# A change to a kernel

A Trainium2 kernel in raw Bass. Each change is traced through the code before it is run; then its result is given, and at the end why.

## The inputs

From the reference program:

~~~python
D_MODEL = 1024
BATCH = 1
SEQ = 256
DEPTH = 2
CTX_LEN = 256
GRID_W = 64
HEAD_DIM = 64
NA_WIDTH = D_MODEL // 2
NA_HEADS = NA_WIDTH // HEAD_DIM
NA_WIN_ROWS = 8
NA_WIN_COLS = 16
NA_QCB = 16
NA_KCB = 32
RW_WIDTH = D_MODEL // 4
RW_HEADS = RW_WIDTH // HEAD_DIM
RW_DECAY_RANK = 64
RW_A_RANK = 64
RW_GATE_RANK = 128
RW_LORA = RW_DECAY_RANK + RW_A_RANK + RW_GATE_RANK
RW_IN = 3 * RW_WIDTH + 2 * RW_LORA
RW_GN_EPS = 64e-5
CV_WIDTH = D_MODEL // 4
CV_CONV_LEN = 31
MIX_WIDTH = NA_WIDTH + RW_WIDTH + CV_WIDTH
IN_WIDTH = 3 * NA_WIDTH + RW_IN + 2 * CV_WIDTH
D_FF = 2816
N_EXPERTS = 8
TOP_K = 2
D_FF_EXPERT = 3584
MOE_BLOCK = 128
N_DENSE_LAYERS = (DEPTH + 1) // 2
N_MOE_LAYERS = DEPTH // 2
RMS_EPS = 1e-6
LN_EPS = 1e-5
D_MIX = D_MODEL
N_Q_HEADS = 8
N_KV_HEADS = 2
GQA_GROUP = N_Q_HEADS // N_KV_HEADS
ATTN_W = N_Q_HEADS * HEAD_DIM
KV_W = N_KV_HEADS * HEAD_DIM
N_SG_HEADS = 4
SG_W = N_SG_HEADS * HEAD_DIM
SG_CHUNK = 128
N_CONV_GROUPS = 4
CONV_K = 3
Q_BLOCK = 128
def setup_inputs(seed=0):
    out = dict(first_inputs(seed))
    for name, value in second_inputs(seed + 1).items():
        if name != "x":
            out[name + "_2"] = value
    return out
def setup_inputs(seed=0):
    import zlib
    import numpy as np
    out = dict(_drawn_inputs(seed))
    spreads = {}
    factors = {'norm1_g': 4.32,
     'na_rpb': 8.0,
     'rw_w2': 3.552,
     'rw_k_k': 3.847,
     'rw_k_a': 3.358,
     'rw_gn_g': 5.64,
     'rw_gn_b': 5.291,
     'cv_dw_b': 4.106,
     'cv_ln_g': 8.0,
     'cv_ln_b': 6.199,
     'norm1_g_2': 3.796,
     'q_norm_g_2': 86.993,
     'k_norm_g_2': 83.574,
     'sg_norm_g_2': 45.24,
     'norm2_g_2': 19.362,
     'norm2_g': 3.282,
     'sg_b_2': 4.489}
    for name, (base, spread) in spreads.items():
        noise = np.random.default_rng([zlib.crc32(name.encode()), seed]).standard_normal(out[name].shape)
        drawn = base * np.exp(spread * noise) if base else spread * noise
        out[name] = jnp.asarray(drawn.astype(out[name].dtype))
    for name, factor in factors.items():
        out[name] = (out[name] * factor).astype(out[name].dtype)
    return out
~~~

## The kernel

This version passes the check below. Parts that the changes do not touch are left out, as marked.

~~~python
from contextlib import ExitStack
import numpy as np
import concourse.bass as bass
from concourse import mybir
F32 = mybir.dt.float32
F32R = mybir.dt.float32r
ACT = mybir.ActivationFunctionType
ALU = mybir.AluOpType
AX = mybir.AxisListType
P = 128
D = 1024
KT = D // P
CTX, LAT = 256, 256
T = CTX + LAT
DH = 64
DEPTH = 2
NA_H, NA_W = 8, 512
RW_W, RW_IN = 256, 1280
CV_TAPS, CV_PAD = 31, 15
D_FF, D_FFE, N_EXP = 2816, 3584, 8
# ... lines 21 to 23 left out
RING = 6
CH = 64
NCH = T // CH
NEG = -1.0e30
FF_UNITS, FFE_UNITS = D_FF // UNIT, D_FFE // UNIT
# ... lines 29 to 47 left out
CON = {}
# ... lines 49 to 54 left out
    CON[_name] = (_at, _at + _n)
    _at += _n
CON_COLS = _at
EPS_RMS, EPS_LN, EPS_GN, EPS_KK = 0, 1, 2, 3
# ... lines 59 to 61 left out
        lo, hi = CON[name]
# ... lines 63 to 73 left out
    two = lambda f, b: [f, f, b, b]
# ... lines 75 to 81 left out
    axis, half, freq = f // 32, (f % 32) // 16, f % 16
    inv = (1.0 / (10000.0 ** (np.arange(16, dtype=np.float32) * np.float32(2.0) / np.float32(32)))).astype(np.float32)
    tok = np.arange(LAT)
# ... lines 85 to 96 left out
    lo, _ = CON["eps"]
    for at, v in ((EPS_RMS, 1e-6), (EPS_LN, 1e-5), (EPS_GN, 64e-5), (EPS_KK, 1e-12)):
# ... lines 99 to 110 left out
    def one(self, name):
        assert self.names[self.i] == name, (self.names[self.i], name)
        self.i += 1
        return self.s.one()
    def at(self, name):
        return self.s.at(self.names.index(name) + 1)
# ... lines 117 to 119 left out
    def one(self, times=1):
        self.m += times
        return 1
    def at(self, k):
        return max(self.n + k, 0) if isinstance(k, int) else k + self.n
def build(nc, parts, xt_in, ct_in, con_in, par1_in, par2_in, lora_in, gate2_in, router_in, bias_in,
          sgw_in, sgb_in, out):
    ctx = ExitStack()
    sb = lambda name, cols: ctx.enter_context(nc.sbuf_tensor(name, [P, cols], F32))
    sems = {}
    def S(name):
        if name not in sems:
            sems[name] = Signal(ctx.enter_context(nc.semaphore(name)))
        return sems[name]
# ... lines 134 to 137 left out
    con = sb("constants", CON_COLS)
# ... lines 139 to 146 left out
    banks = ctx.enter_context(nc.psum_tensor("banks", [P, 8 * 512], F32))
# ... lines 148 to 152 left out
    v3 = lambda a, n: a.rearrange("p (a b) -> p a b", a=n)
    xT, hT, mixT = (v3(b[:, :], KT) for b in (x_buf, h_buf, mix_buf))
    bank = lambda i: banks[:, i * 512:(i + 1) * 512]
    C = lambda name: con[:, CON[name][0]:CON[name][1]]
    Q1 = lambda l, name, i: par1[l][:, P1[name][0] + i:P1[name][0] + i + 1]
    Q2 = lambda l, name, i: par2[l][:, P2[name][0] + i:P2[name][0] + i + 1]
    eps = lambda i: con[:, CON["eps"][0] + i:CON["eps"][0] + i + 1]
# ... lines 160 to 163 left out
        def __init__(self, at=0, buf=None, size=ARENA):
            self.at, self.buf, self.size = at, buf or arena, size
        def take(self, cols, n=None):
            a = self.buf[:, self.at:self.at + cols]
            self.at += cols
            assert self.at <= self.size, self.at
            return v3(a, n) if n else a
        def take_split(self, cols, n=None):
# ... lines 172 to 174 left out
    block = ctx.enter_context(nc.Block())
    loaded = [S(f"part_loaded_{i}") for i in range(RING)]
    used = S("parts_used")
    stream = {"put": 0, "got": 0, "skew": 0, "ahead": 0}
# ... lines 179 to 187 left out
        def _(pe):
            meet(pe)
        @block.scalar
        def _(act):
            meet(act)
        @block.vector
        def _(dve):
            meet(dve)
        @block.gpsimd
        def _(pool):
            meet(pool)
# ... lines 199 to 202 left out
        for _ in range(count):
# ... lines 204 to 222 left out
    def split_high(act, high, n, m, i=None, times=1):
        goal, depth = 16 * (n // RING + 1), high.shape[1]
# ... lines 225 to 230 left out
    def split_low(dve, high, n, m, i=None, times=1):
        goal = m + 1 - stream["ahead"]
        dve.wait_ge(w_high.h, w_high.at(goal) if i is None else w_high.at(i * RING + goal))
        dve.tensor_tensor(low_slots[:, n % RING, :], slots[:, n % RING, :], high[:, m % high.shape[1], :].bitcast(F32),
                          ALU.subtract).then_inc(w_low.h, w_low.one(times))
    def take_split_part(pe, high, n, m, i=None):
        goal = m + 1 - stream["ahead"]
        pe.wait_ge(w_low.h, w_low.at(goal) if i is None else w_low.at(i * RING + goal))
        return high[:, m % high.shape[1], :], low_slots[:, n % RING, :]
    AHEAD = 2
    class Ahead:
        def __init__(self, high, taken, split_here, shared=False):
# ... lines 243 to 250 left out
        def split_low(self, dve):
            for j in range(AHEAD):
                n = self.first + j
                dve.wait_ge(w_high.h, w_high.at(self.here + j + 1))
                dve.tensor_tensor(low_slots[:, n % RING, :], slots[:, n % RING, :], self.high[:, j, :].bitcast(F32),
                                  ALU.subtract).then_inc(w_low.h, w_low.one())
    halves_of = {"h": (hT, v3(mix_split[:, :], KT), v3(h_split[:, :], KT)),
                 "mix": (mixT, v3(h_split[:, :], KT), v3(mix_split[:, :], KT))}
    t_high, t_low = S("tokens_high"), S("tokens_low")
# ... lines 260 to 269 left out
        def square(self, act, k, cols=None, last=True):
# ... lines 271 to 276 left out
        def sum(self, pe, k, before=0):
            pe.wait_ge(self.squared.h, self.squared.at(before + k + 1))
            mm = pe.matmul(bank(MEAN)[:, 0:self.hi - self.lo], C("mean_d"), self.sq[:, k, :], start=k == 0, stop=k == KT - 1)
            if k == KT - 1:
                mm.then_inc(self.mean.h, self.mean.one())
    class Normed:
        def __init__(self, stat, cols, gain, shift, nth=0):
# ... lines 284 to 324 left out
        def on_act(self, act):
            if not self.nth:
                self.take_root(act)
            for k in range(KT):
                self.high(act, k)
        def on_dve(self, dve):
            self.invert(dve)
            for k in range(KT + 1):
                if k < KT:
                    self.scale(dve, k, hT)
                if k:
                    self.low(dve, k - 1)
# ... lines 337 to 339 left out
        def on_act(self, act):
            plain, high, _ = halves_of[self.which]
            for k in range(KT):
                act.activation(high[:, k, self.cols[0]:self.cols[1]], plain[:, k, self.cols[0]:self.cols[1]], ACT.Copy)\
                    .then_inc(t_high.h, t_high.one())
        def on_dve(self, dve):
            plain, high, low = halves_of[self.which]
            for k in range(KT):
                dve.wait_ge(t_high.h, t_high.at(k + 1))
                dve.tensor_tensor(low[:, k, self.cols[0]:self.cols[1]], plain[:, k, self.cols[0]:self.cols[1]],
                                  high[:, k, self.cols[0]:self.cols[1]].bitcast(F32), ALU.subtract).then_inc(t_low.h, t_low.one())
# ... lines 351 to 354 left out
            self.n, self.first = len(self.tiles) // 2, stream["got"]
# ... lines 356 to 358 left out
        def turn(self, pe, m):
            for j in range(2):
                at = 256 + 2 * (4 * m + j)
                o = bank(7)[:, at:at + 8].rearrange("p (w s) -> p w s", w=2)[:, :, 0:2]
                mm = pe.matmul(o, self.rows[:, m % 2, j * P:(j + 1) * P], C("fold"), start=True, stop=True)
            return mm
# ... lines 365 to 410 left out
        ahead = Ahead(next_high, 0, 0)
        @block.sync
        def _(sp):
            load_parts(sp, mod.n)
        @block.tensor
        def _(pe):
            for _ in range(2 * mod.n):
                mod.half(pe)
            mod.last(pe)
            for k in range(KT):
                stat.sum(pe, k)
# ... lines 422 to 449 left out
    def project(tiles, tokens, which, high, after=None):
        ready, free = S("tile_ready"), {"act": S("tile_free_act"), "dve": S("tile_free_dve")}
        first = stream["got"]
        n_parts = tiles[-1]["part"] + 1
        closes = [t + 1 == len(tiles) or tiles[t + 1]["part"] != tiles[t]["part"] for t in range(len(tiles))]
        _, x_high, x_low = halves_of[which]
        depth, ahead = high.shape[1], stream["ahead"]
        @block.sync
        def _(sp):
            load_parts(sp, n_parts)
        @block.scalar
        def _(act):
            if not ahead:
                split_high(act, high, first, 0)
            tokens.on_act(act)
            for m in range(max(ahead, 1), depth):
                split_high(act, high, first + m, m)
        @block.vector
        def _(dve):
            if not ahead:
                split_low(dve, high, first, 0)
            tokens.on_dve(dve)
            for m in range(max(ahead, 1), depth):
                split_low(dve, high, first + m, m)
        def next_high(act, t):
            m = tiles[t]["part"] + depth
            if closes[t] and m < n_parts:
                split_high(act, high, first + m, m)
        def next_low(dve, t):
            m = tiles[t]["part"] + depth
            if closes[t] and m < n_parts:
                split_low(dve, high, first + m, m)
# ... lines 482 to 486 left out
                if "tok" in tile:
                    c = slice(tile["tok"] * P, (tile["tok"] + 1) * P)
# ... lines 489 to 491 left out
                    lo, hi = tile["cols"]
# ... lines 493 to 500 left out
            opening = [t for t in range(len(tiles)) if tiles[t]["part"] == 0]
# ... lines 502 to 508 left out
                if tiles[t]["part"] != part:
                    part = tiles[t]["part"]
                    wh, wl = (v3(w, KT) for w in take_split_part(pe, high, first + part, part))
                if t >= 8:
                    o = tiles[t - 8]["owner"]
# ... lines 514 to 520 left out
        def tile_done(t):
            if closes[t]:
                return used.h, first + tiles[t]["part"] + 1
            return ready.h, ready.at(sum(not c for c in closes[:t + 1]))
# ... lines 525 to 542 left out
    def attention(pairs, q, k, v, scale, k_tile, v_col, at):
        a = Arena(at)
        nk_max = max(len(u[3]) for u in pairs) * P
        pr = a.take(4 * nk_max).rearrange("p (r h k) -> p r h k", r=2, h=2)
        ptr = [v3(a.take(nk_max // P * LAT), nk_max // P) for _ in range(2)]
        st = a.take(2 * 6, 2)
        top = lambda i: st[:, i % 2, 0:2]
        below = lambda i: st[:, i % 2, 2:4]
        total = lambda i: st[:, i % 2, 4:6]
        s_ok, mm_ok, m_ok, e_ok, ri_ok, n_ok, t_ok, c_ok, o_ok, w_ok = (S(f"attn_{x}") for x in (
            "scores", "rowmax", "max", "exp", "inverse", "probs", "probs_turned", "turned_copied", "out", "out_copied"))
        N = len(pairs)
        halves = [slice(0, DH), slice(DH, 2 * DH)]
        score_bank = lambda i, h: bank(2 * (i % 2) + h)
        width = lambda i: len(pairs[i][3]) * P
        @block.tensor
        def _(pe):
# ... lines 560 to 582 left out
            def values(g):
                tile, _, _, vt, _, _ = pairs[2 * g]
# ... lines 585 to 601 left out
        def _(dve):
            def tops(i):
# ... lines 604 to 612 left out
            def normalise(i):
# ... lines 614 to 616 left out
                for h in range(2):
                    p_ = pr[:, i % 2, h, 0:width(i)]
                    dve.tensor_scalar(p_, p_, top(i)[:, h:h + 1], None, ALU.mult).then_inc(n_ok.h, n_ok.one())
            def copy_out(g):
                tile, _, _, _, _, oc = pairs[2 * g]
                dve.wait_ge(o_ok.h, o_ok.at(g + 1))
                dve.tensor_copy(mixT[:, tile, oc:oc + LAT], bank(6 + g % 2)[:, 0:LAT]).then_inc(w_ok.h, w_ok.one())
# ... lines 624 to 631 left out
        def _(act):
            def exp(i):
                act.wait_ge(m_ok.h, m_ok.at(i + 1))
                if i >= 2:
                    act.wait_ge(t_ok.h, t_ok.at(2 * (i - 1)))
                    act.wait_ge(n_ok.h, n_ok.at(2 * (i - 1)))
                for h in range(2):
                    act.activation(pr[:, i % 2, h, 0:width(i)], score_bank(i, h)[:, 0:width(i)], ACT.Exp,
                                   bias=below(i)[:, h:h + 1], scale=scale, accum_out=total(i)[:, h:h + 1])\
                        .then_inc(e_ok.h, e_ok.one())
            def copy_turned(i):
                g, j, nt = i // 2, i % 2, len(pairs[i][3])
                if g >= 1 and not j:
                    act.wait_ge(o_ok.h, o_ok.at(g))
                for h in range(2):
                    act.wait_ge(t_ok.h, t_ok.at(2 * i + h + 1))
                    act.activation(ptr[h][:, 0:nt, j * P:(j + 1) * P], v3(bank(4 + h)[:, 0:nt * P], nt), ACT.Copy)\
                        .then_inc(c_ok.h, c_ok.one())
            for i in range(N + 2):
                if i < N:
                    exp(i)
                if i >= 2:
# ... lines 654 to 660 stand in the diff
            if t == 3:
                pe.wait_ge(added.h, added.at(2))
            if t >= 3:
                stat.sum(pe, t - 3)
# ... lines 665 to 671 stand in the diff
        @block.scalar
        def _(act):
            stat.warm(act)
            for t in range(len(tiles)):
                next_high(act, t)
                act.wait_ge(added.h, added.at(t + 1))
                stat.square(act, t)
                if ahead and t == 3:
                    ahead.split_high(act)
        @block.vector
        def _(dve):
            for t in range(len(tiles)):
                dve.wait_ge(*tile_done(t))
                for s in range(2):
                    a, b = s * CTX, (s + 1) * CTX
                    if not lo <= a < hi:
                        continue
                    ps = bank(t % 8)[:, a - lo:b - lo]
                    ins = dve.tensor_tensor(xT[:, t, a:b], ps, xT[:, t, a:b], ALU.add)
                ins.then_inc(added.h, added.one())
                next_low(dve, t)
                if ahead and t == 3:
# ... lines 694 to 699 left out
    def feed_forward(kind, n_units, c0, residual, tokens, behind=None, stat=None, next_high=None, taps=None, last=False):
# ... lines 701 to 705 left out
        high = ff_high(kind)
        assert stream["ahead"] == AHEAD
        _, x_high, x_low = halves_of["h"]
        ahead = Ahead(next_high or high, 3 * n_units, 3 * n_units - AHEAD, next_high is None) if not last else None
# ... lines 710 to 712 left out
        N = n_units
        B = stream["got"]
# ... lines 715 to 733 left out
        def _(sp):
            load_parts(sp, 2)
            if trips:
                load_looped(sp, trips)
            load_parts(sp, 3 * (n_units - 2 * trips) - 2)
# ... lines 739 to 741 left out
        def _(pe):
            def terms(bk, wh, wl, j, k):
                for n, (w, x) in enumerate(((wh, x_high), (wh, x_low), (wl, x_high))):
                    mm = pe.matmul(bk[:, j * 256:(j + 1) * 256], w[:, k, j * P:(j + 1) * P],
                                   x[:, k, c0:c0 + 256], start=k == 0 and n == 0, stop=k == KT - 1 and n == 2)
                return mm
# ... lines 748 to 904 left out
    def recurrence(l, us, at, taps):
# ... lines 906 to 927 left out
        head_cols = C("head_sum").rearrange("p (h f) -> p h f", h=2)[:, :, 0]
        over_head = lambda a: a.broadcast_to((P, DH))
        hs = [slice(0, DH), slice(DH, 2 * DH)]
# ... lines 931 to 935 left out
        def _(sp):
            sp.dma_start(lora, lora_in[l, :, :].rearrange("p (d n) -> p d n", d=2)).then_inc(lo_in.h, 16)
            sp.dma_start(g2w, gate2_in[l, :, :].rearrange("p (d n) -> p d n", d=2)).then_inc(lo_in.h, 16)
        pairs = [f"{hp}{d}" for d in range(2) for hp in range(2)]
# ... lines 940 to 949 left out
        A_, V_, P_ = Steps(S("rw_act"), an), Steps(S("rw_dve"), vn), Steps(S("rw_pe"), pn)
        W = lambda d, hp: bank(4 * d + hp)
# ... lines 952 to 1049 left out
            dve.tensor_copy(back[:, :, :, 0], run[:, :, :, CH - 1]).then_inc(V_.h, V_.one("first"))
# ... lines 1051 to 1090 left out
        lo = v3(us[:, 6:10, :].rearrange("p a b -> p (a b)"), 4)
        take = lambda: gb.take(512, 8)
# ... lines 1093 to 1095 left out
        X = gb.take(512, 2)
# ... lines 1097 to 1139 left out
        P_, V_, A_ = Steps(S("rc_pe"), pn), Steps(S("rc_dve"), vn), Steps(S("rc_act"), an)
        hs = [slice(0, 64), slice(64, 128)]
# ... lines 1142 to 1147 left out
        for at in places:
# ... lines 1149 to 1161 left out
            def _(sp):
                load_parts(sp, mod.n)
# ... lines 1164 to 1525 left out
            dve.tensor_tensor(bon[:, :, c0:T], bon[:, :, c0:T], bonus[1][:, :, c0:T], ALU.add).then_inc(bnV.h, bnV.one("add"))
# ... lines 1527 to 1532 left out
        lo, hi = cols
        n, nb, n_parts = hi - lo, (hi - lo) // P, 4
        high = Arena(12320).take_split(3 * PART, 3)
        fb = Arena(5120)
        dv, sq = fb.take(4 * n, 4), fb.take(4 * n, 4)
        small = Arena(4096)
        gn_root, gn_inv = small.take(4 * 8, 4), small.take(4 * 8, 4)
        head_cols = C("head_sum").rearrange("p (h f) -> p h f", h=2)[:, :, 0]
        over_head = lambda a: a.broadcast_to((P, DH))
        hs = [slice(0, DH), slice(DH, 2 * DH)]
        _, x_high, x_low = halves_of["mix"]
        order, rows = (0, 2, 1, 3), (0, 1, 2, 3, 6, 7, 4, 5)
        first = stream["got"]
        ready, added, stat = S("tile_ready"), S("x_residual"), Squares(cols, 0)
        ahead = Ahead(next_high_buf, n_parts, n_parts) if next_high_buf is not None else None
        P_ = Steps(S("gn_pe"), [f"m{q}" for q in order] + ["v0", "v2", "e0", "v1", "e2", "v3", "e1", "e3"])
        A_ = Steps(S("gn_act"), ["s0", "s2", "r0", "s1", "r2", "s3", "r1", "r3"])
        V_ = Steps(S("gn_dve"), ["d0", "d2", "d1", "d3", "i0", "i2", "g0", "b0", "add0", "i1", "g2", "b2", "o0",
                                 "i3", "g1", "b1", "add1", "g3", "b3", "o1"])
        def tile_done(t):
            return (used.h, first + t // 2 + 1) if t % 2 else (ready.h, ready.at(t // 2 + 1))
        @block.sync
        def _(sp):
            load_parts(sp, n_parts)
# ... lines 1557 to 1740 left out
    def experts(l, normed):
# ... lines 1742 to 1744 left out
        at = a.at
        rt = a.take(KT * N_EXP, KT)
        W = lambda: a.take(2 * N_EXP, 2)
# ... lines 1748 to 1752 left out
        def _(act):
            act.dma_start(rt, router_in[:, :].rearrange("p (k e) -> p k e", e=N_EXP)).then_inc(rin.h, 16)
# ... lines 1755 to 1757 left out
        A_ = Steps(S("route_act"), ["t0", "e", "t1"])
# ... lines 1759 to 1928 left out
                def take(n, i):
                    pe.wait_ge(wl_ok.h, i * RING + (n + 1))
                    return high[:, n % 3, :], low_slots[:, n % RING, :]
# ... lines 1932 to 2102 left out
        def _(sp):
            sp.wait_ge(S("phase_met").h, 4 * phase["n"])
    mixer_high = Arena(16384).take_split(HIGHS * PART, HIGHS)
    def mixer_inputs(l, tokens):
# ... lines 2107 to 2112 left out
        bias = a.take(2 * NA_H * LAT, 2 * NA_H)
# ... lines 2114 to 2116 left out
        tiles = [dict(part=t // 2, j=t % 2, cols=(first, T), owner="act") for t in range(4)]
# ... lines 2118 to 2122 left out
        tile_done, free, next_high, next_low = project(tiles, tokens, "h", mixer_high)
# ... lines 2124 to 2126 left out
        def _(act):
            act.dma_start(bias, bias_in[l, :, :].rearrange("p (q k) -> p q k", k=LAT)).then_inc(b_in.h, 16)
            for t in range(len(tiles)):
                bk = bank(t % 8)
# ... lines 2131 to 2135 left out
                elif t < 16:
                    p, tok = divmod(t - 8, 4)
# ... lines 2138 to 2153 left out
        def _(dve):
# ... lines 2155 to 2161 left out
            for t in range(16, 26):
# ... lines 2163 to 2166 left out
                                                  ALU.mult, ALU.add).then_inc(side.h, side.one())
                dve.wait_ge(side.h, side.at(i + 1))
                dve.scalar_tensor_tensor(u3[:, :, 0:CTX - 1], p3[:, :, 1:CTX], Q1(l, "mu_next", i),
                                                         u3[:, :, 0:CTX - 1], ALU.mult, ALU.add).then_inc(free["dve"].h, free["dve"].one())
                next_low(dve, t)
            for t in range(28, 30):
                i = t - 28
                dve.wait_ge(*tile_done(t))
                dve.wait_ge(free["act"].h, free["act"].at(18))
                ns = (T - first) // CTX
                dve.tensor_tensor(glu[:, i, 2 - ns:2, CV_PAD:CV_PAD + CTX],
                                                  bank(t % 8)[:, 0:T - first].rearrange("p (s t) -> p s t", s=ns),
                                                  gate[:, i, first:T].rearrange("p (s t) -> p s t", s=ns), ALU.mult).then_inc(free["dve"].h, free["dve"].one())
        end_phase()
        stream["ahead"] = 0
        pairs = [(tile, CTX + t * P, [(CTX, T), (0, CTX)], [2, 3, 0, 1],
                  [bias[:, t * NA_H + 2 * tile + h, :] for h in range(2)], CTX) for tile in range(NA_H // 2) for t in range(2)]
        if ctx_out:
            pairs += [(tile, t * P, [(0, CTX)], [0, 1], None, 0) for tile in range(NA_H // 2) for t in range(2)]
        taps = Taps(l, glu, 0 if ctx_out else 1)
        attention(pairs, q, k, v, 1.0, lambda tile: tile, lambda tile, half: tile * P + half * DH, at)
        return recurrence(l, us, 10 * T, taps)
# ... lines 2189 to 2322 stand in the diff
        act.dma_start(ct[:, :], ct_in[:, :]).then_inc(ready.h, 16)
        act.dma_start(con[:, :], con_in[:, :]).then_inc(ready.h, 16)
        for l in range(DEPTH):
            act.dma_start(par1[l][:, :], par1_in[l, :, :]).then_inc(ready.h, 16)
        act.dma_start(x_buf[:, :], xt_in[:, :]).then_inc(late.h, 16)
        for l in range(DEPTH):
            act.dma_start(par2[l][:, :], par2_in[l, :, :]).then_inc(late.h, 16)
        act.wait_ge(ready.h, 16 * 4)
        act.activation(ct[:, :], ct[:, :], ACT.Silu).then_inc(S("condition").h, S("condition").one())
    end_phase()
    def gated(l_gate, s):
        def put(dve, m, acc):
            cols = xT[:, m, s * CTX:(s + 1) * CTX]
            if l_gate:
                ins = dve.scalar_tensor_tensor(cols, acc, modc(l_gate - 1, 40 + m, s), cols, ALU.mult, ALU.add)
            else:
                ins = dve.tensor_tensor(cols, acc, cols, ALU.add)
            return ins
        return put
    def final_norm(next_high):
        stat, after = Squares(lat, 0), Squares(lat, 2048)
        normed = Normed(stat, lat, lambda k, s: Q1(0, "final_g", k), None)
        ahead = Ahead(next_high, 0, 0)
# ... lines 2346 to 2357 left out
        def _(pe):
            for k in range(KT):
                stat.sum(pe, k)
            pe.wait_ge(normed.rooted.h, normed.rooted.at(1))
            for k in range(KT):
                after.sum(pe, k, KT)
        @block.vector
        def _(dve):
            normed.invert(dve)
            for k in range(KT):
                normed.scale(dve, k, xT)
            ahead.split_low(dve)
# ... lines 2370 to 2372 left out
    lat = (CTX, T)
    stat = Squares((0, T), 0)
    modulation([(0, 0, 16)], late, stat, mixer_high)
    for l in range(DEPTH):
        ctx_out = l < DEPTH - 1
        cols = (0, T) if ctx_out else (CTX, T)
        sums = mixer_inputs(l, Normed(stat, (0, T), gain1(l), lambda t, s, l=l: modc(l, t, s)))
# ... lines 2380 to 2393 left out
    for l in range(DEPTH):
# ... lines 2395 to 2398 left out
        feed_forward("conv", FF_UNITS, CTX, gated(False, 1), normed, stat=stat, next_high=second_high if stat else None,
                     taps=lambda tap, t, l=l: Q2(l, "ffn_w", 44 * tap + t), last=stat is None)
    @block.scalar
    def _(act):
        stored = S("output_stored")
        act.dma_start(out[:, :].rearrange("p (k t) -> p k t", k=KT), xT[:, :, CTX:T]).then_inc(stored.h, 16)
        act.wait_ge(stored.h, 16)
# ... lines 2406 to 2497 left out
~~~

## The check

Each version is built for the chip and then run in the instruction-level simulator with its race detector on. The run must end, and the outputs must be finite and agree with the reference within bounds. A version can fail by a data race, a semaphore race, a deadlock, NaN or inf, wrong values, a read of memory that it has not written, or a refusal by the build. The simulator fills memory that was never written with NaN and refuses most reads of bytes that still belong to an earlier tile.

## Change 1, to the kernel above

~~~diff
--- before.py
+++ after.py
@@ -654,7 +654,8 @@
                     copy_turned(i - 2)
         end_phase()
     def out_project(cols, next_high_buf, n_parts=4):
-        tiles = [dict(part=p, j=j, cols=cols, owner="dve") for p in range(n_parts) for j in range(2)]
+        here = (0, cols[1] - cols[0])
+        tiles = [dict(part=p, j=j, cols=here, owner="dve") for p in range(n_parts) for j in range(2)]
         stat = Squares(cols, 0)
         added = S("x_residual")
         def after(pe, t):
@@ -665,7 +666,7 @@
             if t == len(tiles) - 1:
                 for k in range(t - 2, KT):
                     stat.sum(pe, k)
-        tile_done, free, next_high, next_low = project(tiles, Plain("mix", cols), "mix",
+        tile_done, free, next_high, next_low = project(tiles, Plain("mix", here), "mix",
                                                        Arena(12288).take_split(3 * PART, 3), after)
         lo, hi = cols
         ahead = Ahead(next_high_buf, 0, n_parts) if next_high_buf is not None else None
@@ -2189,134 +2190,338 @@
     second_high = Arena(12288).take_split(3 * PART, 3)
     def second_mixers(l, tokens):
         a = Arena()
-        qk = a.take(5 * LAT, 5)
-        v = a.take(2 * P, 2)
+        qk, v = a.take(5 * LAT, 5), a.take(2 * P, 2)
         sv, su, cb, cc = (a.take(2 * LAT, 2) for _ in range(4))
         cx = a.take(2 * (LAT + 2), 2)
-        qn, sq, sd = a.take(5 * LAT, 5), a.take(7 * LAT, 7), a.take(6 * LAT, 6)
+        qn, sq, sd, sn = a.take(5 * LAT, 5), a.take(7 * LAT, 7), a.take(LAT), a.take(2 * LAT, 2)
         vnt, sgw, sgb, cv = a.take(2 * 2 * P, 2), a.take(4 * P, 4), a.take(P), a.take(2 * LAT, 2)
-        at = a.at
-        lat = (CTX, T)
-        tiles = [dict(part=t // 2, j=t % 2, cols=lat, owner="act") for t in range(4)]
-        tiles += [dict(part=2, j=0, cols=lat, owner="act")]
-        tiles += [dict(part=2, tok=2 + t, cols=lat, owner="act") for t in range(2)]
-        tiles += [dict(part=3 + t // 2, j=t % 2, cols=lat, owner="act") for t in range(8)]
-        tiles += [dict(part=7, j=t, cols=lat, owner="dve") for t in range(2)]
-        tile_done, free, next_high, next_low = project(tiles, tokens, "h", second_high)
-        assert at <= 12288
-        s_in = S("gating_loaded")
+        root_of, inv_of = a.take(20, 10), a.take(20, 10)
+        pr = a.take(4 * LAT).rearrange("p (r h k) -> p r h k", r=2, h=2)
+        ptr = a.take(4 * LAT).rearrange("p (h t k) -> p h t k", h=2, t=2)
+        st = a.take(2 * 6, 2)
+        top, below, total = (lambda i: st[:, i % 2, 0:2]), (lambda i: st[:, i % 2, 2:4]), (lambda i: st[:, i % 2, 4:6])
+        assert a.at <= 12288
+        lo, hi = CTX, T
+        high, ahead, depth = second_high, stream["ahead"], 3
+        first, n_parts, n_tiles = stream["got"], 8, 17
+        _, x_high, x_low = halves_of["h"]
+        part_of = [0, 0, 1, 1, 2, 2, 2] + [3 + t // 2 for t in range(10)]
+        closes = [t == n_tiles - 1 or part_of[t + 1] != part_of[t] for t in range(n_tiles)]
+        tile_bank = lambda t: bank(6 + t % 2)
+        ready, copied, crossed = S("tile_ready"), S("m2_copied"), S("m2_crossed")
+        s_in, pad = S("gating_loaded"), S("conv_pad")
+        head_cols = C("head_sum").rearrange("p (h f) -> p h f", h=2)[:, :, 0]
+        hs = [slice(0, DH), slice(DH, 2 * DH)]
+        squared, summed, rooted, inverse, spread = (S(f"m2_{x}") for x in ("squared", "summed", "rooted", "inverse", "spread"))
+        normal, swapped, turning, g_mean, g_root, g_inv, g_norm, g_turned, g_copied, g_mixed, g_out, taps, c_out = (
+            S(f"m2_{x}") for x in ("normal", "swapped", "rotation", "g_mean", "g_root", "g_inv", "g_norm", "g_turned", "g_copied",
+                                   "g_mixed", "g_out", "taps", "c_out"))
+        s_ok, mm_ok, m_ok, e_ok, ri_ok, n_ok, t_ok, c_ok, o_ok, w_ok = (S(f"attn_{x}") for x in (
+            "scores", "rowmax", "max", "exp", "inverse", "probs", "probs_turned", "turned_copied", "out", "out_copied"))
+        N = 8
+        score_bank = lambda i, h: bank(2 * (i % 2) + h)
+        two = lambda x: x.rearrange("p (o t) -> p o t", o=1).broadcast_to((P, 2, LAT))
+        couple = lambda x, i: x[:, 2 * i:2 * i + 2, :]
+        def tile_done(t):
+            if closes[t]:
+                return used.h, first + part_of[t] + 1
+            return ready.h, ready.at(sum(not c for c in closes[:t + 1]))
+        @block.sync
+        def _(sp):
+            load_parts(sp, n_parts)
+        @block.tensor
+        def _(pe):
+            weights = {}
+            def terms(t, k):
+                p = part_of[t]
+                if p not in weights:
+                    weights[p] = [v3(w, KT) for w in take_split_part(pe, high, first + p, p)]
+                wh, wl = weights[p]
+                o = tile_bank(t)[:, 0:LAT]
+                if t in (5, 6):
+                    c = slice((t - 3) * P, (t - 2) * P)
+                    pairs = [(x[:, k, c], w[:, k, :]) for x, w in ((x_high, wh), (x_high, wl), (x_low, wh))]
+                else:
+                    j = t % 2 if t < 5 else (t + 1) % 2
+                    c = slice(j * P, (j + 1) * P)
+                    pairs = [(w[:, k, c], x[:, k, lo:hi]) for w, x in ((wh, x_high), (wh, x_low), (wl, x_high))]
+                for n, (left, right) in enumerate(pairs):
+                    mm = pe.matmul(o, left, right, start=k == 0 and n == 0, stop=k == KT - 1 and n == 2)
+                if k == KT - 1:
+                    done = used if closes[t] else ready
+                    mm.then_inc(done.h, done.one())
+            def tile(t):
+                pe.wait_ge(copied.h, copied.at(t - 1))
+                for k in range(KT):
+                    terms(t, k)
+            def sums():
+                pe.wait_ge(squared.h, squared.at(5))
+                for t in range(5):
+                    for b in range(2):
+                        i = 2 * t + b
+                        mm = pe.matmul(bank(4)[:, 2 * i:2 * i + 2], sq[:, t, b * P:(b + 1) * P], head_cols, start=True, stop=True)
+                mm.then_inc(summed.h, summed.one())
+            def spread_out():
+                pe.wait_ge(inverse.h, inverse.at(1))
+                for t in (4, 0, 1, 2, 3):
+                    o = bank(2)[:, 0:LAT] if t == 4 else bank(t // 2)[:, (t % 2) * LAT:(t % 2 + 1) * LAT]
+                    for b in range(2):
+                        for j, h in enumerate(hs):
+                            one = inv_of[:, 2 * t + b, j:j + 1].broadcast_to((P, DH))
+                            mm = pe.matmul(o[h, b * P:(b + 1) * P], one, C("ident"), start=True, stop=True)
+                    if t in (4, 1, 3):
+                        mm.then_inc(spread.h, spread.one())
+            def swap(i):
+                pe.wait_ge(normal.h, normal.at(i + 1))
+                if i == 0:
+                    mm = pe.matmul(bank(3)[:, 0:LAT], C("swap"), qn[:, 4, :], start=True, stop=True)
+                else:
+                    for t in (2 * i - 2, 2 * i - 1):
+                        mm = pe.matmul(bank(i - 1)[:, (t % 2) * LAT:(t % 2 + 1) * LAT], C("swap"), qn[:, t, :], start=True, stop=True)
+                mm.then_inc(swapped.h, swapped.one())
+            def gate_mean():
+                pe.wait_ge(squared.h, squared.at(7))
+                for i in range(2):
+                    mm = pe.matmul(bank(5)[:, 0:LAT], C("mean_cv"), sq[:, 5 + i, :], start=i == 0, stop=i == 1)
+                mm.then_inc(g_mean.h, g_mean.one())
+            def gate_turn():
+                pe.wait_ge(g_norm.h, g_norm.at(2))
+                for c in range(2):
+                    for i in range(2):
+                        mm = pe.transpose(bank(5)[:, c * 256 + i * P:c * 256 + (i + 1) * P], sn[:, i, c * P:(c + 1) * P],
+                                          C("ident"))
+                mm.then_inc(g_turned.h, g_turned.one())
+            def gate_mix():
+                pe.wait_ge(g_copied.h, g_copied.at(1))
+                pe.wait_ge(s_in.h, 32 * (l + 1))
+                for h in range(4):
+                    for c in range(2):
+                        o = bank(5)[hs[h % 2], (h // 2) * LAT + c * P:(h // 2) * LAT + (c + 1) * P]
+                        pe.matmul(o, vnt[:, c, h * DH:(h + 1) * DH], sgw[:, h, :], start=True, stop=False)
+                        at = CON["sel"][0] + h * P
+                        mm = pe.matmul(o, con[0:4, at:at + DH], sgb[0:4, :], start=False, stop=True)
+                mm.then_inc(g_mixed.h, g_mixed.one())
+            def scores(i):
+                j, t = divmod(i, 2)
+                pe.wait_ge(turning.h, turning.at(3 * (j // 2 + 2)))
+                if i >= 2:
+                    pe.wait_ge(e_ok.h, e_ok.at(2 * (i - 1)))
+                for h, part in enumerate(hs):
+                    mm = pe.matmul(score_bank(i, h)[:, 0:LAT], qk[part, j, t * P:(t + 1) * P], qk[part, 4, :], start=True, stop=True)
+                mm.then_inc(s_ok.h, s_ok.one())
+            def turn(i):
+                pe.wait_ge(n_ok.h, n_ok.at(2 * (i + 1)))
+                if i:
+                    pe.wait_ge(c_ok.h, c_ok.at(i))
+                for h in range(2):
+                    for t in range(2):
+                        mm = pe.transpose(bank(4)[:, h * LAT + t * P:h * LAT + (t + 1) * P], pr[:, i % 2, h, t * P:(t + 1) * P],
+                                          C("ident"))
+                mm.then_inc(t_ok.h, t_ok.one())
+            def values(g):
+                pe.wait_ge(c_ok.h, c_ok.at(2 * (g + 1)))
+                if g:
+                    pe.wait_ge(w_ok.h, w_ok.at(g))
+                else:
+                    pe.wait_ge(g_out.h, g_out.at(2))
+                for t in range(2):
+                    for h, part in enumerate(hs):
+                        mm = pe.matmul(bank(5)[part, 0:LAT], v[:, t, h * DH:(h + 1) * DH], ptr[:, h, t, :], start=t == 0, stop=t == 1)
+                mm.then_inc(o_ok.h, o_ok.one())
+            for k in range(KT):
+                pe.wait_ge(t_low.h, t_low.at(k + 1))
+                for t in range(2):
+                    terms(t, k)
+            for t in range(2, 7):
+                tile(t)
+            sums()
+            tile(7)
+            spread_out()
+            tile(8)
+            swap(0)
+            swap(1)
+            tile(9)
+            gate_mean()
+            swap(2)
+            tile(10)
+            for i in range(N + 3):
+                if i < N:
+                    scores(i)
+                if i == 0:
+                    gate_turn()
+                if i == 1:
+                    gate_mix()
+                if i >= 3 and (i - 3) % 2:
+                    values((i - 3) // 2)
+                if 2 <= i <= N + 1:
+                    turn(i - 2)
+                if 11 + i < n_tiles:
+                    tile(11 + i)
+        stream["got"] += n_parts
         @block.scalar
         def _(act):
+            tokens.on_act(act)
+            for m in range(max(ahead, 1), depth):
+                split_high(act, high, first + m, m)
             act.dma_start(sgw, sgw_in[l, :, :].rearrange("p (h n) -> p h n", h=4)).then_inc(s_in.h, 16)
             act.dma_start(sgb[0:4, :], sgb_in[l, :, :]).then_inc(s_in.h, 16)
-            for t in range(15):
+            def tile_out(t):
                 act.wait_ge(*tile_done(t))
-                bk = bank(t % 8)
+                b = tile_bank(t)
+                if t < 5:
+                    act.activation(sq[:, t, :], b[:, 0:LAT], ACT.Square).then_inc(squared.h, squared.one())
+                if t in (7, 8):
+                    act.activation(sq[:, t - 2, :], b[:, 0:LAT], ACT.Square).then_inc(squared.h, squared.one())
                 if t < 5:
                     o = qk[:, t, :]
                 elif t < 7:
                     o = v[:, t - 5, :]
                 else:
                     o = (sv, su, cb, cc)[(t - 7) // 2][:, (t - 7) % 2, :]
-                at_ = P if 5 <= t < 7 else 0
-                act.activation(o, bk[:, at_:LAT], ACT.Copy).then_inc(free["act"].h, free["act"].one())
-                next_high(act, t)
+                act.activation(o, b[:, P if t in (5, 6) else 0:LAT], ACT.Copy).then_inc(copied.h, copied.one())
+                m = part_of[t] + depth
+                if closes[t] and m < n_parts:
+                    split_high(act, high, first + m, m)
+            def exp(i):
+                act.wait_ge(m_ok.h, m_ok.at(i + 1))
+                if i >= 2:
+                    act.wait_ge(t_ok.h, t_ok.at(i - 1))
+                for h in range(2):
+                    act.activation(pr[:, i % 2, h, :], score_bank(i, h)[:, 0:LAT], ACT.Exp, bias=below(i)[:, h:h + 1],
+                                   scale=DH ** -0.5, accum_out=total(i)[:, h:h + 1]).then_inc(e_ok.h, e_ok.one())
+            def copy_turned(i):
+                g, j = divmod(i, 2)
+                if g and not j:
+                    act.wait_ge(o_ok.h, o_ok.at(g))
+                act.wait_ge(t_ok.h, t_ok.at(i + 1))
+                act.activation(ptr[:, :, :, j * P:(j + 1) * P], bank(4).rearrange("p (h t k) -> p h t k", h=2, t=2), ACT.Copy)\
+                    .then_inc(c_ok.h, c_ok.one())
+            for t in range(7):
+                tile_out(t)
+            act.wait_ge(summed.h, summed.at(1))
+            act.activation(root_of, v3(bank(4)[:, 0:20], 10), ACT.Sqrt, bias=eps(EPS_RMS), scale=1.0 / DH)\
+                .then_inc(rooted.h, rooted.one())
+            for t in range(7, 10):
+                tile_out(t)
+            act.wait_ge(g_mean.h, g_mean.at(1))
+            act.activation(sd, bank(5)[:, 0:LAT], ACT.Sqrt, bias=eps(EPS_RMS)).then_inc(g_root.h, g_root.one())
+            tile_out(10)
+            for i in range(N + 2):
+                if i < N:
+                    exp(i)
+                if i == 0:
+                    act.wait_ge(g_turned.h, g_turned.at(1))
+                    act.activation(vnt.rearrange("p c n -> p (c n)"), bank(5), ACT.Copy).then_inc(g_copied.h, g_copied.one())
+                if i >= 2:
+                    copy_turned(i - 2)
+                if 11 + i < 15:
+                    tile_out(11 + i)
         @block.vector
         def _(dve):
-            pad = S("conv_pad")
+            tokens.on_dve(dve)
+            for m in range(max(ahead, 1), depth):
+                split_low(dve, high, first + m, m)
             dve.memset(cx[:, :, 0:1], 0.0).then_inc(pad.h, pad.one())
             dve.memset(cx[:, :, LAT + 1:LAT + 2], 0.0).then_inc(pad.h, pad.one())
-            for t in range(15):
-                next_low(dve, t)
+            def next_low(t):
+                m = part_of[t] + depth
+                if closes[t] and m < n_parts:
+                    split_low(dve, high, first + m, m)
+            def norm(i):
+                dve.wait_ge(spread.h, spread.at(i + 1))
+                if i == 0:
+                    dve.scalar_tensor_tensor(qn[:, 4, :], qk[:, 4, :], Q2(l, "k_g", 0), bank(2)[:, 0:LAT], ALU.mult, ALU.mult)\
+                        .then_inc(normal.h, normal.one())
+                else:
+                    dve.scalar_tensor_tensor(couple(qn, i - 1), couple(qk, i - 1), Q2(l, "q_g", 0), v3(bank(i - 1), 2),
+                                             ALU.mult, ALU.mult).then_inc(normal.h, normal.one())
+            def rotate(i):
+                dve.wait_ge(swapped.h, swapped.at(i + 1))
+                dve.wait_ge(normal.h, normal.at(i + 1))
+                if i == 0:
+                    x, n, sw, sin, cos = qk[:, 4, :], qn[:, 4, :], bank(3)[:, 0:LAT], C("sin"), C("cos")
+                else:
+                    x, n, sw, sin, cos = couple(qk, i - 1), couple(qn, i - 1), v3(bank(i - 1), 2), two(C("sin")), two(C("cos"))
+                dve.tensor_tensor(x, sw, sin, ALU.mult).then_inc(turning.h, turning.one())
+                dve.tensor_tensor(n, n, cos, ALU.mult).then_inc(turning.h, turning.one())
+                dve.wait_ge(turning.h, turning.at(3 * i + 2))
+                dve.tensor_tensor(x, x, n, ALU.add).then_inc(turning.h, turning.one())
+            def tops(i):
+                dve.wait_ge(s_ok.h, s_ok.at(i + 1))
+                if i >= 2:
+                    dve.wait_ge(e_ok.h, e_ok.at(2 * (i - 1)))
+                    dve.wait_ge(n_ok.h, n_ok.at(2 * (i - 1)))
+                for h in range(2):
+                    dve.tensor_reduce(top(i)[:, h:h + 1], score_bank(i, h)[:, 0:LAT], AX.X, ALU.max).then_inc(mm_ok.h, mm_ok.one())
+                dve.wait_ge(mm_ok.h, mm_ok.at(2 * (i + 1)))
+                dve.tensor_scalar(below(i), top(i), -DH ** -0.5, None, ALU.mult).then_inc(m_ok.h, m_ok.one())
+            def normalise(i):
+                dve.wait_ge(e_ok.h, e_ok.at(2 * (i + 1)))
+                dve.reciprocal(top(i), total(i)).then_inc(ri_ok.h, ri_ok.one())
+                dve.wait_ge(ri_ok.h, ri_ok.at(i + 1))
+                for h in range(2):
+                    p_ = pr[:, i % 2, h, :]
+                    dve.tensor_scalar(p_, p_, top(i)[:, h:h + 1], None, ALU.mult).then_inc(n_ok.h, n_ok.one())
+            def copy_out(g):
+                dve.wait_ge(o_ok.h, o_ok.at(g + 1))
+                dve.tensor_copy(mixT[:, g, 0:CTX], bank(5)[:, 0:LAT]).then_inc(w_ok.h, w_ok.one())
+            for t in range(7):
+                next_low(t)
+            dve.wait_ge(rooted.h, rooted.at(1))
+            dve.reciprocal(inv_of, root_of).then_inc(inverse.h, inverse.one())
+            for i in range(3):
+                norm(i)
+            next_low(8)
+            rotate(0)
+            rotate(1)
+            rotate(2)
+            dve.wait_ge(g_root.h, g_root.at(1))
+            dve.reciprocal(sd, sd).then_inc(g_inv.h, g_inv.one())
+            dve.wait_ge(g_inv.h, g_inv.at(1))
+            dve.wait_ge(copied.h, copied.at(9))
             for i in range(2):
-                dve.wait_ge(*tile_done(15 + i))
-                dve.wait_ge(free["act"].h, free["act"].at(15))
-                dve.tensor_tensor(cx[:, i, 1:LAT + 1], bank((15 + i) % 8)[:, 0:LAT], cc[:, i, :], ALU.mult).then_inc(free["dve"].h, free["dve"].one())
+                dve.scalar_tensor_tensor(sn[:, i, :], sv[:, i, :], Q2(l, "sg_g", i), sd, ALU.mult, ALU.mult)\
+                    .then_inc(g_norm.h, g_norm.one())
+            next_low(10)
+            for i in range(N + 5):
+                if i < N:
+                    tops(i)
+                if 1 <= i <= N:
+                    normalise(i - 1)
+                if i == 2:
+                    dve.wait_ge(g_mixed.h, g_mixed.at(1))
+                    dve.wait_ge(copied.h, copied.at(11))
+                    for j in range(2):
+                        dve.tensor_tensor(mixT[:, 4 + j, 0:CTX], bank(5)[:, j * LAT:(j + 1) * LAT], su[:, j, :], ALU.mult)\
+                            .then_inc(g_out.h, g_out.one())
+                if i >= 5 and i % 2 and (i - 5) // 2 < N // 2:
+                    copy_out((i - 5) // 2)
+                if 11 + i < 15:
+                    next_low(11 + i)
+                if 6 <= i <= 7:
+                    j = i - 6
+                    dve.wait_ge(*tile_done(15 + j))
+                    dve.wait_ge(copied.h, copied.at(15))
+                    dve.tensor_tensor(cx[:, j, 1:LAT + 1], tile_bank(15 + j)[:, 0:LAT], cc[:, j, :], ALU.mult)\
+                        .then_inc(crossed.h, crossed.one())
+                if 8 <= i <= 10:
+                    tap = i - 8
+                    dve.wait_ge(crossed.h, crossed.at(2))
+                    dve.wait_ge(pad.h, pad.m)
+                    if tap:
+                        dve.wait_ge(taps.h, taps.at(2 * tap))
+                    for j in range(2):
+                        w, x = Q2(l, "conv_w", 2 * tap + j), cx[:, j, tap:tap + LAT]
+                        ins = dve.tensor_scalar(cv[:, j, :], x, w, None, ALU.mult) if tap == 0 else \
+                            dve.scalar_tensor_tensor(cv[:, j, :], x, w, cv[:, j, :], ALU.mult, ALU.add)
+                        ins.then_inc(taps.h, taps.one())
+                if i == 11:
+                    dve.wait_ge(taps.h, taps.at(6))
+                    dve.wait_ge(copied.h, copied.at(13))
+                    for j in range(2):
+                        dve.tensor_tensor(mixT[:, 6 + j, 0:CTX], cv[:, j, :], cb[:, j, :], ALU.mult).then_inc(c_out.h, c_out.one())
         end_phase()
         stream["ahead"] = 0
-        sA, sP, sV = S("m2_act"), S("m2_pe"), S("m2_dve")
-        A_ = Steps(sA, [f"sq{t}" for t in range(7)] + [f"rt{t}" for t in range(6)] + ["tn0", "tn1"])
-        P_ = Steps(sP, [f"ms{t}" for t in range(6)] + [f"sw{t}" for t in range(5)] + ["vt", "mixed"])
-        V_ = Steps(sV, ["c00", "c01", "c10", "c11", "c20", "c21", "cm0", "cm1"] + [f"i{t}" for t in range(6)] +
-                   [f"n{t}" for t in range(7)] + [f"{x}{t}" for t in range(5) for x in ("sin", "cos", "rot")] + ["g0", "g1"])
-        bk = lambda t: bank(t)[:, 0:LAT]
-        @block.scalar
-        def _(act):
-            for t in range(7):
-                act.activation(sq[:, t, :], qk[:, t, :] if t < 5 else sv[:, t - 5, :], ACT.Square).then_inc(A_.h, A_.one(f"sq{t}"))
-            for t in range(6):
-                act.wait_ge(P_.h, P_.at(f"ms{t}"))
-                act.activation(sd[:, t, :], bk(t), ACT.Sqrt, bias=eps(EPS_RMS),
-                                                 scale=1.0 / DH if t < 5 else 1.0).then_inc(A_.h, A_.one(f"rt{t}"))
-            act.wait_ge(P_.h, P_.at("vt"))
-            for c in range(2):
-                act.activation(vnt[:, c, :], bank(6)[:, c * 256:(c + 1) * 256], ACT.Copy).then_inc(A_.h, A_.one(f"tn{c}"))
-        @block.tensor
-        def _(pe):
-            for t in range(5):
-                pe.wait_ge(A_.h, A_.at(f"sq{t}"))
-                pe.matmul(bk(t), C("head_sum"), sq[:, t, :], start=True, stop=True).then_inc(P_.h, P_.one(f"ms{t}"))
-            pe.wait_ge(A_.h, A_.at("sq6"))
-            for i in range(2):
-                mm = pe.matmul(bk(5), C("mean_cv"), sq[:, 5 + i, :], start=i == 0, stop=i == 1)
-            mm.then_inc(P_.h, P_.one("ms5"))
-            for t in range(5):
-                pe.wait_ge(V_.h, V_.at(f"n{t}"))
-                pe.matmul(bk(t), C("swap"), qn[:, t, :],
-                                            start=True, stop=True).then_inc(P_.h, P_.one(f"sw{t}"))
-            pe.wait_ge(V_.h, V_.at("n6"))
-            for c in range(2):
-                for i in range(2):
-                    mm = pe.transpose(bank(6)[:, c * 256 + i * P:c * 256 + (i + 1) * P], sq[:, 5 + i, c * P:(c + 1) * P],
-                                      C("ident"))
-            mm.then_inc(P_.h, P_.one("vt"))
-            pe.wait_ge(A_.h, A_.at("tn1"))
-            pe.wait_ge(s_in.h, 32 * (l + 1))
-            for h in range(4):
-                hs = slice((h % 2) * DH, (h % 2) * DH + DH)
-                for c in range(2):
-                    o = bank(7)[hs, (h // 2) * LAT + c * P:(h // 2) * LAT + (c + 1) * P]
-                    pe.matmul(o, vnt[:, c, h * DH:(h + 1) * DH], sgw[:, h, :], start=True, stop=False)
-                    lo = CON["sel"][0] + h * P
-                    mm = pe.matmul(o, con[0:4, lo:lo + DH], sgb[0:4, :], start=False, stop=True)
-            mm.then_inc(P_.h, P_.one("mixed"))
-        @block.vector
-        def _(dve):
-            for tap in range(3):
-                dve.wait_ge(sV.h, sV.m)
-                for i in range(2):
-                    w, x = Q2(l, "conv_w", 2 * tap + i), cx[:, i, tap:tap + LAT]
-                    ins = dve.tensor_scalar(cv[:, i, :], x, w, None, ALU.mult) if tap == 0 else \
-                        dve.scalar_tensor_tensor(cv[:, i, :], x, w, cv[:, i, :], ALU.mult, ALU.add)
-                    ins.then_inc(V_.h, V_.one(f"c{tap}{i}"))
-            dve.wait_ge(sV.h, sV.m)
-            for i in range(2):
-                dve.tensor_tensor(mixT[:, 6 + i, CTX:T], cv[:, i, :], cb[:, i, :], ALU.mult).then_inc(V_.h, V_.one(f"cm{i}"))
-            for t in range(6):
-                dve.wait_ge(A_.h, A_.at(f"rt{t}"))
-                dve.reciprocal(sd[:, t, :], sd[:, t, :]).then_inc(V_.h, V_.one(f"i{t}"))
-            dve.wait_ge(sV.h, sV.m)
-            for t in range(5):
-                dve.scalar_tensor_tensor(qn[:, t, :], qk[:, t, :], Q2(l, "q_g" if t < 4 else "k_g", 0),
-                                                          sd[:, t, :], ALU.mult, ALU.mult).then_inc(V_.h, V_.one(f"n{t}"))
-            dve.wait_ge(P_.h, P_.at("ms5"))
-            for i in range(2):
-                dve.scalar_tensor_tensor(sq[:, 5 + i, :], sv[:, i, :], Q2(l, "sg_g", i), sd[:, 5, :],
-                                                              ALU.mult, ALU.mult).then_inc(V_.h, V_.one(f"n{5 + i}"))
-            for t in range(5):
-                dve.wait_ge(P_.h, P_.at(f"sw{t}"))
-                dve.tensor_tensor(qk[:, t, :], bk(t), C("sin"),
-                                                     ALU.mult).then_inc(V_.h, V_.one(f"sin{t}"))
-                dve.tensor_tensor(qn[:, t, :], qn[:, t, :], C("cos"), ALU.mult).then_inc(V_.h, V_.one(f"cos{t}"))
-                dve.wait_ge(sV.h, sV.m)
-                dve.tensor_tensor(qk[:, t, :], qk[:, t, :], qn[:, t, :], ALU.add).then_inc(V_.h, V_.one(f"rot{t}"))
-            dve.wait_ge(P_.h, P_.at("mixed"))
-            for i in range(2):
-                dve.tensor_tensor(mixT[:, 4 + i, CTX:T], bank(7)[:, i * LAT:(i + 1) * LAT], su[:, i, :],
-                                                   ALU.mult).then_inc(V_.h, V_.one(f"g{i}"))
-        end_phase()
-        pairs = [(j, t * P, [(0, LAT)], [0, 1], None, CTX) for j in range(4) for t in range(2)]
-        attention(pairs, qk, qk, v, DH ** -0.5, lambda tile: 4, lambda tile, half: half * DH, at)
     ready, late = S("inputs_loaded"), S("tokens_loaded")
     @block.scalar
     def _(act):
~~~

### Trace

1. The diff, hunk by hunk.
- `out_project`: `here = (0, cols[1] - cols[0])` goes to the tiles and to `Plain("mix", here)`. The residual loop keeps the old `cols`.
- Arena in `second_mixers`: `sd` shrinks to one tile. `sn`, `root_of`, `inv_of`, `pr`, `ptr` and `st` are added.
- Sync and PE: `project` is replaced by an inline schedule. Tiles go to banks 6 and 7, sums to bank 4, spreading and swaps to banks 0 to 3, gating and values to bank 5, scores to banks 0 to 3, turned probabilities to bank 4.
- Act: `tile_out`, roots, `exp` and `copy_turned` share one phase.
- DVE: `norm`, `rotate`, `tops`, `normalise`, gating and taps share that phase. Results go to `mixT[..., 0:CTX]`.
- Removed: the separate normalising phase, its `end_phase()` and the `attention` call.

2. Does `out_project` still add to the right tokens? For `cols=(256,512)`, `here=(0,256)`. The adder uses `lo, hi = cols`, skips s=0, and for s=1 takes `bank(t % 8)[:, 0:256]` into `xT[:, t, 256:512]`. All eight `mixT` tiles have writers: 0 to 3 in `copy_out`, 4 and 5 in `g_out`, 6 and 7 in `c_out`, all in columns 0 to 255. The indices agree.

3. Space: qk 1280, v 256 (1536), four gating and conv buffers 2048 (3584), cx 516 (4100), qn 1280 (5380), sq 1792 (7172), sd 256 (7428), sn 512 (7940), vnt 512 (8452), sgw 512 (8964), sgb 128 (9092), cv 512 (9604), roots 40 (9644), pr 1024 (10668), ptr 1024 (11692), st 12 (11704). This is 584 columns below the 12288 where `second_high` starts. Closed by `assert a.at <= 12288`.

4. Weight parts. `part_of` gives 0,0,1,1,2,2,2,3,3,...,7,7, so tiles 1,3,6,8,10,12,14,16 close. Splits of parts 3,4,5,6,7 follow tiles 1,3,6,8,10. With `ahead` 2, the opening loop splits part 2 only. DVE covers the same tiles through `range(7)`, `next_low(8)` and `next_low(10)`. Act waits `tile_done(t)` before each split. The counts close, given that the earlier phase leaves `ahead` at 2; its call lines are partly left out.

5. Banks 6 and 7. `tile(t)` waits `copied.at(t - 1)`, which covers tile t-2, the previous occupant of the same bank. Tile 2 needs 1 copy, tile 10 needs 9, and tile 16 needs 15 (tile 14, bank 6). Square precedes Copy on Act, whose queue is strict FIFO. What the token normalisation holds in bank `MEAN` is in lines left out. The visible order makes PE wait `t_low.at(k + 1)` first.

6. Sums and spread. Twenty columns of bank 4 come from `head_cols` of two columns. Root and reciprocal keep [10, 2]. `spread_out` multiplies a broadcast of 64 columns by `ident`, giving inv[n] in each row of the head's half. Increments arrive after t=4, 1 and 3, so `spread` is 1, 2, 3, and `norm(i)` waits `i + 1`. Each `norm` reads the bank just completed while PE fills another: bank 2, then 0, then 1. The DVE op has one PSUM input, which is legal under the PSUM page of the Trainium skill. Closed.

7. Swaps. `swap(0)` fills bank 3, `swap(1)` fills bank 0, and `swap(2)` fills bank 1 with tiles 2 and 3 at columns 0:256 and 256:512. Each waits `normal.at(i + 1)`, so the matching `norm` has finished reading the bank it overwrites. `rotate(i)` waits `swapped.at(i + 1)` and reads that bank in its first op:
`dve.tensor_tensor(x, sw, sin, ALU.mult).then_inc(turning.h, turning.one())`.
The values of `turning` are 1 to 3 for `rotate(0)` (bank 3), 4 to 6 for `rotate(1)` (bank 0) and 7 to 9 for `rotate(2)` (bank 1). Bank 1 is therefore known to be read only once `turning` reaches 7.

8. Is bank 1 free when the scores start? `scores(0)` has j=0, so its wait is `turning.at(3 * (0 // 2 + 2))`, which is 6. The `e_ok` wait is skipped because `i >= 2` is false. It writes `score_bank(0, 0)` = bank 0 and `score_bank(0, 1)` = bank 1, columns 0:256. Bank 0 is covered by 6. Bank 1 still holds `swap(2)` for `rotate(2)`, whose read comes after the sixth increment.

9. Could something else order them? Between `swap(2)` and `scores(0)` PE runs only `tile(10)`.
- Its wait is `copied.at(9)`, an Act count reached at tile 8. That copy waits for nothing from `rotate(2)`.
- Its weights are part 4, already taken at tile 9 and split by DVE in `next_low(3)`, long before the rotations.
- `gate_mean` comes before `swap(2)` and waits on Act's squares.
- Act's `tile_out(8)` and `tile_out(9)` wait on PE. The root of `g_mean` waits on PE too.
No chain leads from `rotate(2)`'s first op to `scores(0)`. The suspicion stands: a DVE read and a PE write of bank 1, columns 0:256, in all four quadrants, are unordered. `tile(10)`'s 24 matmuls may make the read finish first in time, but that is not an order. If the two overlap, the PSUM page calls it a bank collision, since any two engines on one bank and quadrant collide.

10. `scores(1)` writes banks 2 and 3, last read by `norm(0)` and `rotate(0)`. Both precede `turning` 6 on DVE. `scores(2)` waits `e_ok.at(2)` for banks 0 and 1. Only the first pair is exposed.

11. Gating in bank 5: mean, Act root, DVE inverse, `g_norm`, transposes, Act copy, mix, `g_out`, then `values(0)` after `g_out.at(2)`. The chain is complete. Later `values(g)` wait `w_ok.at(g)`. Tiles 7 and 8 of `sv` are covered by `copied.at(9)`, and `su` by `copied.at(11)`.

12. Attention trips. `exp(2)` waits `t_ok.at(1)`, after `turn(0)` at PE trip 2. `copy_turned(2)` waits `o_ok.at(1)` from `values(0)` at PE trip 4, which needs `c_ok` 2 from Act trip 3. The last `values(3)` is at trip 10, inside `range(11)`, and `copy_out(3)` is at DVE trip 11, inside `range(13)`. Tiles 15 and 16 run at PE trips 4 and 5, and DVE takes them at 6 and 7. No cycle of waits appears.

13. Columns 0:255 of `mixT` are written while later tiles read `x_high[:, k, 256:512]`. The column ranges are disjoint even if the high half shares that storage.

14. Weighing: space, weights, gating and attention waits close. The one fault is `scores(0)`, whose wait of 6 should have covered 7 for bank 1. It is missing from the waits on every schedule, though the damage itself depends on timing. The values may well come out right in simulated time, so the race detector is expected to be what objects: a data race on PSUM bank 1 between `rotate(2)` and `scores(0)`.

Verdict before the run: it fails with a data race (chance of passing: 12 in 100).

### Result

The version failed with a data race.

~~~text
PsumBankConflict: PSUM bank conflict (core 0): PE WRITE(banks) and the earlier DVE READ(banks) both use PSUM bank 1, partitions 0-31, and nothing orders them: the earlier instruction is DVE instruction #1729 and engine PE is only synchronized with DVE instructions through #1728.
Prior Instruction I-18401 : DVE TensorTensor wait:S[m2_normal]>=3 out=[dt.float32@arena_set+512:[[22680, 128], [1, 512]]] in=[dt.float32@banks_set+512:[[4096, 128], [1, 512]], dt.float32@constants_set+2624:[[4052, 128], [0, 2], [1, 256]]] op=AluOpType.mult  update:S[m2_rotation]++1
Current Instruction I-17933 :  PE Matmult out=[dt.float32@banks_set+512:[[4096, 128], [1, 256]]] in=[dt.float32@arena_set+1452544:[[22680, 64], [1, 256]], dt.float32@arena_set+1451520:[[22680, 64], [1, 128]]] start_tensor_calc=True stop_tensor_calc=True tile_size=(64, 128) tile_position=(64, 0)  update:S[attn_scores]++1
~~~

## Trying a fix

Steps 8 and 9 found this. DVE #1729 reads 512 columns of bank 1 in `rotate(2)`; PE, synchronized through #1728, the sixth `turning` increment, writes there for head 1 of `scores(0)`. The repair must wait past the seventh; 9 also covers every rotated operand.

~~~diff
--- before.py
+++ after.py
@@ -2304,5 +2304,5 @@
             def scores(i):
                 j, t = divmod(i, 2)
-                pe.wait_ge(turning.h, turning.at(3 * (j // 2 + 2)))
+                pe.wait_ge(turning.h, turning.at(9))
                 if i >= 2:
                     pe.wait_ge(e_ok.h, e_ok.at(2 * (i - 1)))
~~~

All three rotations now precede every score, so the bank 1 read is ordered before its overwrite. The count 9 is exactly what `rotate(0)` to `rotate(2)` post. They need only `swap(2)`, already issued by PE before `scores(0)`, so no cycle appears. Space is unchanged. The remaining risk is a second fault in gating, attention or left-out lines, which this stop hid; the printed chains look closed. Chance of passing: 79 in 100.

The patched version passed the check.

The run confirms that waiting for 9 removes the race and uncovers no further fault in the simulator; the patched version was not run on a chip. It cures the fault but adds more order than needed: 7 suffices for `scores(0)` to `scores(3)`, so the repair need not "wait past the seventh" increment, only for it. "They need only `swap(2)`" is false: `rotate(i)` also waits `normal.at(i + 1)`, and `next_low(8)` comes first, which waits for Act's split of part 6. What these need from PE, the spreading and tile 8 among it, PE issues before `scores(0)`.

## Why change 1 failed

The deciding rule is in the PSUM page of the Trainium skill: two engines that use one bank and quadrant need a semaphore between them, for a read against a write as well. Before the change an `end_phase()` stood between the rotations and `attention`. The merged phase has only the counts in `scores` in its place. On a chip an overlap would raise `PSUM_COLLISION` and spoil reads; `tile(10)` in between makes that a matter of timing.

The trace in hindsight. The forecast before the first run was right. Steps 8 and 9 decided it and hold, with the `turning` counts of step 7. One detail of step 7 is false: it says that each `swap` overwrites the bank that the matching `norm` has read, but `swap(0)` writes bank 3 while `norm(0)` reads bank 2. It is true of `swap(1)` and `swap(2)`. Recounted: the arena total 11704, the split parts after tiles 1, 3, 6, 8 and 10, the `turning` values and the 24 matmuls of `tile(10)` all hold. Step 10's claim that only the first pair is exposed rests on the printed waits: `scores(2)` waits for `exp(0)`, which waits for `tops(0)`, and DVE issues that after `rotate(2)`. The patched run does not test the claim, since its line raises the wait of `scores(0)` to `scores(3)` alike. That pass settles the doubts about space, gating, weights and deadlock for this simulator. Step 4 rested on left-out lines for `ahead`, and step 5 for bank `MEAN`; step 13 did not know the storage of `x_high`.

To carry over. When phases are merged and PSUM banks are reused without a barrier, list for each bank and quadrant the last access by another engine, read or write, and the semaphore count it posts. Check that the next access waits for that count or is ordered after it by a chain of other waits, the first trip above all, where the guarded waits are skipped.
